# A change to a kernel

A Trainium2 kernel in raw Bass. Each change is traced through the code before it is run; then its result is given, and at the end why.

## The inputs

From the reference program:

~~~python
D_MODEL = 1024
BATCH = 1
SEQ = 128
DEPTH = 1
DEC_BATCH = 1
DEC_SEQ = 256
PAST_LEN = 128
GRID_W = 64
EPS = 1e-6
GLA_HEADS = 4
GLA_DK = 64
GLA_DV = 128
GLA_GATE_RANK = 16
GLA_GATE_NORM = 16.0
GLA_CHUNK = 32
GLA_KEY_W = GLA_HEADS * GLA_DK
GLA_VAL_W = GLA_HEADS * GLA_DV
MLA_HEADS = 4
Q_LORA = 256
KV_LORA = 128
NOPE_DIM = 64
ROPE_DIM = 32
V_DIM = 128
QK_DIM = NOPE_DIM + ROPE_DIM
MLA_OUT_W = MLA_HEADS * V_DIM
ROPE_THETA = 10000.0
ATTN_BLOCK = 128
MIX_W = GLA_VAL_W + MLA_OUT_W
IN_WIDTHS = (GLA_KEY_W, GLA_KEY_W, GLA_VAL_W, GLA_VAL_W, GLA_GATE_RANK, GLA_GATE_RANK, Q_LORA, KV_LORA, ROPE_DIM)
D_IN = sum(IN_WIDTHS)
N_EXPERTS = 64
TOP_K = 8
N_GROUPS = 8
TOPK_GROUPS = 4
D_EXPERT = 256
ROUTED_SCALE = 2.5
MOE_BLOCK = 128
kernel_name = 'hybrid_gla_mla_moe_diffusion_step'
~~~

The reference program's inputs, by name, type and shape:

~~~text
x_prompt: float32 [1, 128, 1024]
x_sample: float32 [1, 256, 1024]
c: float32 [1, 1024]
state_gla_fwd: float32 [1, 1, 4, 64, 128]
state_gla_bwd: float32 [1, 1, 4, 64, 128]
cache_mla_ckv: float32 [1, 1, 128, 128]
cache_mla_krope: float32 [1, 1, 128, 32]
c_ctx: float32 [1024]
w_ada: float32 [1, 1024, 6144]
b_ada: float32 [1, 6144]
g_norm1: float32 [1, 1024]
g_norm2: float32 [1, 1024]
w_in: float32 [1, 1024, 1984]
w_gk_fwd: float32 [1, 16, 256]
b_gk_fwd: float32 [1, 256]
w_gk_bwd: float32 [1, 16, 256]
b_gk_bwd: float32 [1, 256]
g_gla_out: float32 [1, 128]
g_q_lora: float32 [1, 256]
w_uq: float32 [1, 256, 384]
g_kv_lora: float32 [1, 128]
w_ukv: float32 [1, 128, 768]
g_qk_q: float32 [1, 96]
g_qk_k: float32 [1, 96]
w_out: float32 [1, 1024, 1024]
w_router: float32 [1, 1024, 64]
b_router: float32 [1, 64]
w_exp_gate: float32 [1, 64, 1024, 256]
w_exp_up: float32 [1, 64, 1024, 256]
w_exp_down: float32 [1, 64, 256, 1024]
w_sh_gate: float32 [1, 1024, 256]
w_sh_up: float32 [1, 1024, 256]
w_sh_down: float32 [1, 256, 1024]
~~~

## The kernel

This version passes the check below. Parts that the changes do not touch are left out, as marked.

~~~python
from contextlib import ExitStack
import numpy as np
import concourse.bass as bass
from concourse import mybir
F32 = mybir.dt.float32
F32R = mybir.dt.float32r
BF16 = mybir.dt.bfloat16
I32 = mybir.dt.int32
ALU = mybir.AluOpType
ACT = mybir.ActivationFunctionType
AX = mybir.AxisListType
P = 128
D = 1024
NC = D // P
NT = 3
TOK = NT * P
EPS = 1e-6
GH, GDK, GDV = 4, 64, 128
MH, NOPE, ROPE, VD = 4, 64, 32, 128
# ... lines 20 to 40 left out
def shape_constants():
    i = np.arange(P)
    ident = np.eye(P, dtype=np.float32)
    before = (i[:, None] <= i[None, :]).astype(np.float32)
    after = (i[:, None] >= i[None, :]).astype(np.float32)
# ... lines 46 to 66 left out
    first = quarter < np.where(wide, 3, 2)
    ranks = np.where(first, unit - 1, FREE - unit)
    ranks[0] = np.where(first[0], FREE, FREE + 1)
# ... lines 70 to 95 left out
for _n, _w in (("g_gla_out", GDV), ("g_q_lora", QL), ("g_kv_lora", KL), ("g_qk_q", QK), ("g_qk_k", QK), ("b_router", NE)):
# ... lines 97 to 101 left out
def rows_pc(w, n):
    return w.rearrange("(p c) n -> p c n", c=NC)
def build(nc, A, O):
    ctx = ExitStack()
    with ctx:
        base = (nc.sbuf_base + 63) // 64 * 64
        def at(name, off, shape, dt=F32):
            return nc.alloc_sbuf_tensor_at(name, shape, dt, offset=base + int(off * KB))
        def sem(name):
            return ctx.enter_context(nc.semaphore(name))
        keep = at("keep", 0, [P, KEEP_W])
        small = at("small", 2.5, [P, 600])
        x_sb = at("x_sb", 10, [P, NT, D])
        prob = at("prob", 10, [P, MH, TOK])
        cqT = at("cqT", 16, [P, 2, TOK])
        ckvnT = at("ckvnT", 19, [P, 4 * P])
        hT = at("hT", 22, [P, NC, TOK])
        probT = at("probT", 22, [P, MH, NT, P])
        prob0 = at("prob0", 28, [P, MH, P])
        prob0T = at("prob0T", 30, [P, MH, P])
        mixedT = at("mixedT", 156, [P, NC, 2 * P])
        mixed = at("mixed", 34, [P, NT, D])
        mla = at("mla", 46, [P, NT, QL + KL + ROPE])
        val = at("val", 50.875, [P, 4, MH, VD])
        key = at("key", 58.875, [P, 4, MH, QK])
        qry = at("qry", 64.875, [P, NT, MH, QK])
        keyT = at("keyT", 69.375, [QK, MH, 4 * P])
        qryT = at("qryT", 77.375, [QK, MH, TOK])
        tconst = at("tconst", 83.375, [P, CONST_W - KEEP_W - LATE_W])
        rows = at("rows", 87.25, [P, ROW_W])
        krope = at("krope", 90.25, [P, 4, ROPE])
        ckvn = at("ckvn", 90.75, [P, 4, KL])
# ... lines 134 to 137 left out
        w_g = at("w_g", 140, [P, NC, 512])
        w_out = at("w_out", 124, [P, NC, D])
# ... lines 140 to 144 left out
        state0 = at("state0", 118, [P, 2, 2, GDV])
        state1 = at("state1", 120, [P, 4, 2, GDV])
        ada1 = at("ada1", 156, [P, NC, 2, 512])
        ada2 = [at("ada2a", 156, [P, 2 * D]), at("ada2b", 179, [P, 2 * D])]
        w_uq = at("w_uq", 164, [P, 2, MH * QK])
        w_ukv = at("w_ukv", 167, [P, MH * (NOPE + VD)])
        modrow = at("modrow", 171, [P, 2, 512])
        g2m = at("g2m", 175, [P, 512])
        v_sb = at("v_sb", 187, [P, NT, GH * GDV])
        g_sb = at("g_sb", 193, [P, NT, GH * GDV])
        qkT = at("qkT", 199, [P, 4, TOK])
        stateP = at("stateP", 199, [P, 2, 2, GH, GDV])
        mod1 = at("mod1", 34, [P, 2, 256])
        sq = at("sq", 42, [P, D])
        sq2 = at("sq2", 34, [P, 4 * MH * QK])
        osq = at("osq", 20, [P, GH * GDV])
        ident, strict, ones = (keep[:, k * P:(k + 1) * P] for k in range(3))
        slotrow = keep[:, 3 * P:3 * P + PAIR]
        TCW, o = {}, 0
        for n, (_, w) in CW.items():
            if n not in KEEP + LATE:
                TCW[n] = (o, w)
                o += w
        def tc(n):
            return tconst[:, TCW[n][0]:TCW[n][0] + TCW[n][1]]
        def row(n):
            return rows[:, RW[n][0]:RW[n][0] + RW[n][1]]
# ... lines 172 to 196 left out
        ss2, v2, r2, t2 = sm(2, NT), sm(2, NT), sm(2, NT), sm(2, NT)
# ... lines 198 to 200 left out
        nmax, psum_p, rden = sm(NT, MH), sm(NT, MH), sm(NT, MH)
        gsm = sm(3, 12)
        gex = sm(3, 12)
        gtot = sm(2, NT)
        gqs = at("gqs", 9.0, [P, QK])
        ps = ctx.enter_context(nc.psum_tensor("ps", [P, 8, 512], F32))
        names = ("consts_in x_in cols_in w_mla_in w_qk_in w_v_in w_g_in w_u_in cache_in state_in brow_in bank0_zero modrow_zero "
                 "w_out_in silu_ready mod1_sb modT_done xn_ready h_ready xT_done xT_sb proj_done proj_sb "
# ... lines 209 to 215 stand in the diff
        gt1 = at("gt1", 164, [P, 2, D])
        add2 = at("add2", 172, [P, 2, D])
        mul2 = [at("mul2p", 16, [P, D]), at("mul2s", 180, [P, D])]
        xtmp = at("xtmp", 118, [P, D])
        w_router = at("w_router", 122, [P, NC, NE])
        x1 = at("x1", 46, [P, NT, D])
        sq3 = at("sq3", 186, [P, D])
        h2 = at("h2", 34, [P, NT, D])
        h2T = at("h2T", 62, [P, NC, TOK])
        xg = at("xg", 10, [P, 2, D])
        slot_row = at("slot_row", 9, [P, 2], I32)
        w_shgu = at("w_shgu", 94, [P, 2, NC, DE])
        w_shd = at("w_shd", 174, [P, 2, D])
        sh_sil = at("sh_sil", 61, [P, DE])
        sh_a = [at(f"sh_a{t}", 58 + t, [P, DE]) for t in range(NT)]
        sh_aT = [at(f"sh_aT{t}", (201, 202, 123)[t], [P, 2, P]) for t in range(NT)]
        acc = at("acc", 34, [P, NT, D])
# ... lines 233 to 239 left out
        raw_dn = [[at(f"raw_dn{k}{j}", ((110, 156), (164, 26))[k][j], [P, 2, D]) for j in range(2)] for k in range(2)]
        yhigh = at("yhigh", 124, [P, 2, D], F32R)
        ylow = at("ylow", 132, [P, 2, D], F32R)
        xs = at("xs", 62, [P, NC, PAIR])
        ys = at("ys", 70, [P, 2, D], F32R)
        yscaled = at("yscaled", 70, [P, 2, D])
# ... lines 246 to 258 left out
        gt2 = at("gt2", 18, [P, 2, D])
        h2_dram = nc.dram_tensor("h2_spill", [TOK, D], F32, kind="Internal").ap()
        mod_dram = nc.dram_tensor("mod_spill", [4, 2, D], F32, kind="Internal").ap()
# ... lines 262 to 295 left out
        names2 = ("x1_in w_router_in shgu_in shd_in late_in x1_ready sq_done h2_ready "
# ... lines 297 to 299 left out
                 "turned ast_ready y_done yh_done yl_done scat_done acc_done").split()
# ... lines 301 to 309 left out
                + ["A00", "A01", "kendT0", "kendT1", "U0", "U1", "p0T", "o0"] + [f"p1T{h}" for h in range(MH)]
                + ["A10", "A11", "pv0", "pv1", "o1", "mT00", "mT01"] + [f"p2T{h}" for h in range(MH)]
                + ["A20", "A21", "pv2", "mT10", "mT11", "o2", "mT20", "mT21"]
                + ["pos", "key", "tabR", "tabP", "tabG", "tabJ", "tabK", "start"])
        misc_no = {n: k for k, n in enumerate(misc)}
        act_misc = ("kendT0", "kendT1", "U0", "U1", "p0T")
        freed_no, freed_all = {}, 0
        for n in misc:
# ... lines 318 to 324 stand in the diff
        hr = [f"{n}{t}{x}" for t in range(NT) for n, x in (("h", 0), ("h", 1), ("r", ""))] \
            + [f"sa{t}" for t in range(NT)]
        hr_no = {n: k for k, n in enumerate(hr)}
        NADA = 16
        def mbank(n, w=512):
            return ps[:, 5 + misc_no[n] % 3, 0:w]
        def pbank(n, w=512):
            return ps[:, proj_no[n] % 4, 0:w]
# ... lines 333 to 348 left out
        def _(sp):
            def load(dst, src, s, n=16):
                sp.dma_start(dst, src).then_inc(S[s], n)
            load(keep[:, 0:P], A["c_keep"][:, 0:P], "consts_in")
            load(x_sb[:, 0, :], A["x_prompt"][0], "x_in")
            load(x_sb[:, 1:3, :], A["x_sample"][0].rearrange("(t p) d -> p t d", p=P), "x_in")
            load(cols[:, 0:44], A["c_cols"], "cols_in")
            w_ada = rows_pc(A["w_ada"][0], 6 * D)
            w_in = A["w_in"][0].rearrange("(c p) n -> p c n", p=P)
            low, high = slice(0, NC // 2), slice(NC // 2, NC)
            for h in range(2):
                for c in range(NC):
                    if h:
                        sp.wait_ge(S["ada1_used"], c + 1)
                    cols_ = w_ada[:, c, 0:2 * D].rearrange("p (j n) -> p j n", j=2)[:, :, h * 512:(h + 1) * 512]
                    sp.dma_start(ada1[:, c], cols_).then_inc(ada1_in[c], 16)
                if not h:
                    load(w_mla[:, low], w_in[:, low, 1536:1984], "w_mla_in")
            load(w_qk[:, low], w_in[:, low, 0:512], "w_qk_in")
            load(w_mla[:, high], w_in[:, high, 1536:1984], "w_mla2_in")
            load(w_qk[:, high], w_in[:, high, 0:512], "w_qk2_in")
            load(tconst[:], A["c_trunk"], "consts_in")
            load(keep[:, P:], A["c_keep"][:, P:], "consts_in")
            load(rows[:], A["c_rows"].partition_broadcast(P), "consts_in")
            load(wgk[:], A["c_wgk"], "consts_in")
            load(krope[:, 3, :], A["cache_mla_krope"][0, 0], "cache_in")
            load(ckvn[:, 3, :], A["cache_mla_ckv"][0, 0], "cache_in")
            load(w_v[:], w_in[:, :, 512:1024], "w_v_in")
            load(w_g[:], w_in[:, :, 1024:1536], "w_g_in")
            sp.wait_ge(S["ada1_used"], 2 * NC)
            load(w_uq[:], A["w_uq"][0].rearrange("(p c) n -> p c n", c=2), "w_u_in")
            load(w_ukv[:], A["w_ukv"][0], "w_u_in")
            bias = A["b_ada"][0:1, 2 * D:].rearrange("a (j n m) -> a j n m", n=4, m=512)
            sp.wait_ge(S["modrow_zero"], 1)
            for n in range(4):
                load(modrow[32 * n:32 * n + 2], bias[:, :, n].partition_broadcast(2), "brow_in")
            for n in range(2):
                load(g2m[32 * n:32 * n + 2], A["g_norm2"][0:1, n * 512:(n + 1) * 512].partition_broadcast(2), "brow_in")
            for k in range(NADA):
                j, c = k // NC, k % NC
# ... lines 389 to 394 stand in the diff
                    load(state0[:, 1], A["state_gla_bwd"][0, 0].rearrange("(b h) k v -> (h k) b v", h=2), "state_in")
# ... lines 396 to 408 stand in the diff
            for s in range(2):
                load(gt1[:, s], mod_dram[0, s:s + 1].partition_broadcast(P), "gt1_in")
            for s in range(2):
                load(add2[:, s], mod_dram[1, s:s + 1].partition_broadcast(P), "nm_in")
                load(mul2[s][:], mod_dram[2, s:s + 1].partition_broadcast(P), "nm_in")
            sp.wait_ge(S["misc_act"], 4)
            for d, name in ((0, "new_fwd"), (1, "new_bwd")):
                sp.dma_start(O[name][0, 0].rearrange("(b h) k v -> (h k) b v", h=2), state1[:, d]).then_inc(S["out_done"], 16)
            sp.wait_ge(S["misc_done"], misc_no["pv2"] + 1)
            sp.dma_start(x1[:, 1:3, :], A["x_sample"][0].rearrange("(t p) d -> p t d", p=P)).then_inc(S["x1_in"], 16)
            sp.wait_ge(S["misc_done"], misc_no["o2"] + 1)
            sp.wait_ge(S["out_done"], 64)
            sp.dma_start(w_router[:], rows_pc(A["w_router"][0], NE)).then_inc(S["w_router_in"], 16)
# ... lines 422 to 427 left out
            def gate_up_of(e):
                return A["c_gate_up"][e].rearrange("p (c n) -> p c n", c=NC)
            def down_of(e):
                return A["w_exp_down"][0, e].rearrange("(p c) n -> p c n", c=2)
# ... lines 432 to 434 left out
            sp.dma_start(w_shgu[:, 0], rows_pc(A["w_sh_gate"][0], DE)).then_inc(S["shgu_in"], 16)
            sp.dma_start(w_shgu[:, 1], rows_pc(A["w_sh_up"][0], DE)).then_inc(S["shgu_in"], 16)
            sp.dma_start(late[:], A["c_late"]).then_inc(S["late_in"], 16)
# ... lines 438 to 448 left out
            sp.dma_start(w_shd[:], A["w_sh_down"][0].rearrange("(p c) n -> p c n", c=2)).then_inc(S["shd_in"], 16)
# ... lines 450 to 484 left out
        def _(pe):
            def mm(out, l, r, first, last):
                return nc.tensor.matmul(out, l, r, start=first, stop=last)
# ... lines 488 to 495 left out
            def open_proj(n):
                k = proj_no[n]
                if k >= 4:
                    pe.wait_ge(S["proj_sb"], k - 3)
                return pbank(n)
            ada_next = [0]
            def ada(n=1):
                for _ in range(n):
                    k = ada_next[0]
                    if k >= NADA:
                        return
                    j, c = k // NC, k % NC
                    pe.wait_ge(ada2_in[k % 2], 16 * (k // 2 + 1))
                    if j and c == 0:
                        pe.wait_ge(S["ada2_sb"], j)
                    for n in range(4):
                        last = mm(ps[32 * n:32 * n + 2, 4, :], silu_c[:, c, :], ada2[k % 2][:, n * 512:(n + 1) * 512], c == 0, c == NC - 1)
                    last.then_inc(S["ada2_done"], 1)
                    ada_next[0] += 1
# ... lines 515 to 531 left out
            def token_rows(n, t, w, cs=range(NC)):
                o = (open_proj(n) if cs[0] == 0 else pbank(n))[:, 0:w.shape[2]]
                for c in cs:
                    if n == "mla0":
                        pe.wait_ge(S["h_ready"], c + 1)
                    last = mm(o, hT[:, c, t * P:(t + 1) * P], w[:, c, :], c == 0, c == NC - 1)
                if cs[-1] == NC - 1:
                    last.then_inc(S["proj_done"], 1)
            def qk_rows(k, cs=range(NC)):
                if cs[0] == 0 and k:
                    pe.wait_ge(S["lr_sb"], NT)
# ... lines 543 to 545 left out
                if cs[-1] == NC - 1:
                    last.then_inc(S["proj_done"], 1)
# ... lines 548 to 566 left out
            first, second = range(NC // 2), range(NC // 2, NC)
            pe.wait_ge(S["mod1_sb"], 1)
            token_rows("mla0", 0, w_mla, first)
# ... lines 570 to 572 left out
            token_rows("mla1", 1, w_mla, first)
            for c in range(3, 6):
                ada1_piece(1, c)
            token_rows("mla2", 2, w_mla, first)
# ... lines 577 to 581 left out
            qk_rows(0, first)
            pe.wait_ge(S["w_mla2_in"], 16)
            for t in range(NT):
                token_rows(f"mla{t}", t, w_mla, second)
            pe.wait_ge(S["w_qk2_in"], 16)
            for k in range(4):
                qk_rows(k, second if k == 0 else range(NC))
                if k == 0:
                    pe.wait_ge(S["lr_sb"], NT)
# ... lines 591 to 594 left out
                if k > 1:
                    ada()
                if k == 1:
# ... lines 598 to 614 left out
                    ada()
            pe.wait_ge(S["w_v_in"], 16)
            token_rows("v0", 0, w_v)
            ada(2)
# ... lines 619 to 624 left out
                        .then_inc(S["misc_done"], 1)
            pe.wait_ge(S["misc_sb"], freed_no["cqT1"])
            for t in range(NT):
                o = open_misc(f"qm{t}")
                for c in range(2):
                    last = mm(o[:, 0:MH * QK], cqT[:, c, t * P:(t + 1) * P], w_uq[:, c, :], c == 0, c == 1)
                last.then_inc(S["misc_done"], 1)
            ada()
            for t in (1, 2):
# ... lines 634 to 642 stand in the diff
                for t in range(4):
                    last = nc.tensor.transpose(o[0:QK, t * P:(t + 1) * P], key[:, t, h, :], ident)
                last.then_inc(S["misc_done"], 1)
            pe.wait_ge(S["qry_ready"], 1)
            for h in range(MH):
                o = open_misc(f"qryT{h}")
                for t in range(NT):
# ... lines 650 to 664 stand in the diff
                o = [open_misc(f"A{t}{par}") for par in range(2)]
                last = [None, None]
                for hh in range(2):
                    for d in range(2):
                        for par in range(2):
                            r = slice(par * GDK, (par + 1) * GDK)
                            last[par] = mm(o[par][:, (hh * 2 + d) * P:(hh * 2 + d + 1) * P],
                                           decay_m[r, d * 2 + hh, t * P:(t + 1) * P],
                                           decay_p[r, d * 2 + hh, t * P:(t + 1) * P], True, True)
                for par in range(2):
                    last[par].then_inc(S["misc_done"], 1)
            def gla_out(t):
                pe.wait_ge(S["attn_ready"], t + 1)
# ... lines 678 to 680 left out
                for h in range(GH):
                    oh = o[:, h * GDV:(h + 1) * GDV]
                    last = mm(oh, attn[:, h % 2, h // 2, 0, :], v_sb[:, t, h * GDV:(h + 1) * GDV], True, not t)
# ... lines 684 to 690 left out
                    pe.wait_ge(S["prob_ready"], 4 + (t - 1) * MH + h + 1)
                    for k in range(NT):
                        last = nc.tensor.transpose(o[:, k * P:(k + 1) * P], prob[:, h, k * P:(k + 1) * P], ident)
                    last.then_inc(S["misc_done"], 1)
            def prob_v(t):
                pe.wait_ge(S["misc_sb"], freed_no[f"p{t}T3"])
                o = open_misc(f"pv{t}")
                for h in range(MH):
# ... lines 699 to 705 stand in the diff
            for n in range(2):
                o = open_misc(f"kendT{n}")
# ... lines 708 to 713 stand in the diff
                o = open_misc(f"U{n}")
                for m in range(2):
                    k = 2 * n + m
                    for h in range(GH):
                        r = h % 2 * GDK
                        last = mm(o[r:r + GDK, (m * 2 + h // 2) * GDV:(m * 2 + h // 2 + 1) * GDV],
                                  kendT[:, k, h // 2, r:r + GDK], v_sb[:, combos[k][1], h * GDV:(h + 1) * GDV], True, True)
                last.then_inc(S["misc_done"], 1)
            pe.wait_ge(S["prob_ready"], 4)
            o = open_misc("p0T")
            for h in range(MH):
                last = nc.tensor.transpose(o[:, h * P:(h + 1) * P], prob0[:, h, :], ident)
# ... lines 726 to 731 stand in the diff
            for h in range(MH):
                last = mm(o[:, h * VD:(h + 1) * VD], prob0T[:, h, :], val[:, 0, h, :], True, True)
            last.then_inc(S["misc_done"], 1)
            def mixed_t(t):
                pe.wait_ge(S["mix_done"], t + 1)
                for n in range(2):
                    o = open_misc(f"mT{t}{n}")
                    for c in range(4):
                        last = nc.tensor.transpose(o[:, c * P:(c + 1) * P], mixed[:, t, 4 * n + c::NC], ident)
                    last.then_inc(S["misc_done"], 1)
            def out_half(t, n, cs=range(NC)):
                k = wo_no[f"wo{t}{n}"]
                if cs[0] == 0:
                    pe.wait_ge(S["misc_sb"], freed_no[f"mT{t}1"])
                    if k == 0:
                        pe.wait_ge(S["ada2_sb"], 2)
                    elif k < 3:
                        pe.wait_ge(S["proj_sb"], proj_no["s21"] + 1)
                    else:
# ... lines 751 to 756 stand in the diff
            def open_hr(n):
                k = hr_no[n]
                if k < 2:
                    pe.wait_ge(S["proj_sb"], len(proj))
                else:
                    pe.wait_ge(S["hr_sb"], k - 1)
                return hbank(n)
            def h2_t(t):
# ... lines 765 to 804 left out
            scores(2)
            gla_out(1)
            mixed_t(0)
            pe.wait_ge(S["w_out_in"], 16)
# ... lines 809 to 832 left out
            def gate_slots(first, bank=3):
                for k in range(first == 0, 2) if isinstance(first, int) else range(2):
                    for t in range(NT):
                        g = gmov[:, t, first + k, :] if isinstance(first, int) else gmov[:, t, bass.ds(first + k, 1), :].rearrange("p a b -> p (a b)")
# ... lines 837 to 902 left out
            def tokens_t(half, n, first=False):
                bank = 2 if first and n else 4 + 2 * half + n
# ... lines 905 to 1058 left out
        def _(act):
# ... lines 1060 to 1070 left out
            def take(n, out, w=512, rowsn=P, scale=None):
                act.wait_ge(S["proj_done"], proj_no[n] + 1)
                i = pbank(n, w)[0:rowsn]
                if scale is None:
                    nc.scalar.copy(out, i).then_inc(S["proj_sb"], 1)
                else:
                    nc.scalar.mul(out, i, scale).then_inc(S["proj_sb"], 1)
            nc.scalar.preload_act_table_set("natural_log_exp_and_others")
# ... lines 1079 to 1081 left out
            for t in range(NT):
                i = nc.scalar.activation(sq[:, 0:D], x_sb[:, t, :], ACT.Square, accum_out=ss1[:, t:t + 1])
# ... lines 1084 to 1089 left out
            for t in range(NT):
                act.wait_ge(S["proj_done"], proj_no[f"mla{t}"] + 1)
                nc.scalar.copy(lrM[:, t], pbank(f"mla{t}")[:, 0:32].unsqueeze(1).to_broadcast([P, 4, 32])).then_inc(S["lr_sb"], 1)
                nc.scalar.copy(mla[:, t, :], pbank(f"mla{t}")[:, 32:448]).then_inc(S["proj_sb"], 1)
            act.wait_ge(S["proj_sb"], NT)
# ... lines 1095 to 1098 left out
            root(v2, t2, r2)
            for k in range(2):
                take(f"qk{k}", qkT[:, k, :], TOK, P, GDK ** -0.5)
# ... lines 1102 to 1105 left out
            for k in range(2, 4):
                take(f"qk{k}", qkT[:, k, :], TOK)
            act.wait_ge(S["gate_d"], 1)
            nc.scalar.activation(gex, gsm, ACT.Exp, scale=1.0 / GATE_NORM).then_inc(S["decay_ready"], 1)
            nc.scalar.activation(decay_p[:], decay_m[:], ACT.Exp, scale=1.0 / GATE_NORM).then_inc(S["decay_ready"], 1)
            act.wait_ge(S["decay_ready"], 2)
            nc.scalar.activation(decay_m[:], decay_m[:], ACT.Exp, scale=-1.0 / GATE_NORM).then_inc(S["decay_ready"], 1)
            take("v0", v_sb[:, 0, :])
            root(vk, tk, rk)
# ... lines 1115 to 1121 stand in the diff
            act.wait_ge(S["max_ready"], 1)
            for h in range(MH):
                i = nc.scalar.activation(prob0[:, h, :], pbank("s0")[:, h * P:(h + 1) * P], ACT.Exp,
                                         bias=nmax[:, 0, h:h + 1], accum_out=psum_p[:, 0, h:h + 1])
                i.then_inc(S["prob_ready"], 1)
            act.wait_ge(S["prob_ready"], MH)
            act.sem_inc(S["proj_sb"], 1)
            def gla_copy(n, out):
                act.wait_ge(S["misc_done"], misc_no[n] + 1)
                nc.scalar.copy(out, mbank(n)).then_inc(S["misc_act"], 1)
            for t in (1, 2):
                if t == 2:
                    act.wait_ge(S["misc_done"], misc_no["p1T3"] + 1)
                for h in range(MH):
                    if t == 1 and h == 3:
                        for n in range(2):
                            gla_copy(f"kendT{n}", kendT[:, 2 * n:2 * n + 2].rearrange("p k b j -> p (k b j)"))
                    act.wait_ge(S["max_ready"], 1 + (t - 1) * MH + h + 1)
                    nc.scalar.activation(prob[:, h, :], pbank(f"s{t}{h}", TOK), ACT.Exp,
                                         bias=nmax[:, t, h:h + 1], accum_out=psum_p[:, t, h:h + 1])\
                        .then_inc(S["prob_ready"], 1)
                    act.wait_ge(S["prob_ready"], MH + (t - 1) * MH + h + 1)
                    act.sem_inc(S["proj_sb"], 1)
                if t == 1:
# ... lines 1146 to 1152 stand in the diff
                    act.wait_ge(S["x1_half"], 1)
                    nc.scalar.activation(sq3[:, 0:512], x1[:, t, 0:512], ACT.Square, accum_out=ssa).then_inc(S["sq_half"], 1)
                h = slice(512 if t == 2 else 0, D)
                act.wait_ge(S["x1_ready"], t + 1)
                nc.scalar.activation(sq3[:, h], x1[:, t, h], ACT.Square, accum_out=ss3[:, t:t + 1]).then_inc(S["sq_done"], 1)
                act.wait_ge(S["sq_done"], t + 1)
                root(v3[:, t:t + 1], t3[:, t:t + 1], r3[:, t:t + 1])
            def h2_take(t):
                for n in range(1 if t == 2 else 2):
# ... lines 1162 to 1169 left out
            def shared_silu(t):
# ... lines 1171 to 1173 left out
                nc.scalar.activation(sh_sil[:], wbank(f"sg{t}")[:, 0:DE], ACT.Silu).then_inc(S["sh_sil_ready"], 1)
# ... lines 1175 to 1194 left out
            def silu(p, half):
# ... lines 1196 to 1198 left out
                nc.scalar.activation(sil[:], ps[:, 0, 0:DE], ACT.Silu).then_inc(S["silu_done"], 1)
# ... lines 1200 to 1253 left out
        def _(dve):
# ... lines 1255 to 1268 left out
            def take(n):
                dve.wait_ge(S["misc_done"], misc_no[n] + 1)
                return mbank(n)
            def freed(i):
                i.then_inc(S["misc_sb"], 1)
            def mod_rows(j):
                dve.wait_ge(S["ada2_done"], NC * (j + 1))
                dve.wait_ge(S["brow_in"], 16 * 6)
                m = modrow[0:98, j]
                last = V.tensor_tensor(m, m, ps[0:98, 4, :], ALU.add)
                if j:
                    own(last)
                    for n in range(2):
                        m = modrow[32 * n:32 * n + 2, 1]
                        last = V.scalar_tensor_tensor(m, m, 1.0, g2m[32 * n:32 * n + 2], ALU.add, ALU.mult)
                        own(last) if not n else None
                last.then_inc(S["ada2_sb"], 1)
# ... lines 1286 to 1292 left out
            V.tensor_scalar(v1, ss1, 1.0 / D, EPS, ALU.mult, ALU.add).then_inc(S["rn_in"], 1)
# ... lines 1294 to 1317 left out
            own(V.tensor_scalar(v2[:, 0, :], ss2[:, 0, :], 1.0 / QL, EPS, ALU.mult, ALU.add))
            V.tensor_scalar(v2[:, 1, :], ss2[:, 1, :], 1.0 / KL, EPS, ALU.mult, ALU.add).then_inc(S["rn_in"], 1)
            dve.wait_ge(S["rn_in"], 2)
            i = take("lrT")
            freed(V.tensor_copy(lrT[:], i[:, 0:TOK]))
            root(v2, t2, r2)
# ... lines 1324 to 1332 left out
            dve.wait_ge(S["proj_done"], proj_no["mla2"] + 1)
            for k in range(4):
                i = take(f"z{k}")
                freed(V.tensor_scalar(decay_m[:, k, :], i[:, 0:TOK], gkcol[:, k:k + 1], None, ALU.add))
            i = take("ckvT")
            freed(V.tensor_copy(ckvnT[:], i))
            for c in range(2):
                i = take(f"cqT{c}")
# ... lines 1341 to 1359 left out
            V.tensor_scalar(gsm[:, 1, 6:12].unsqueeze(2), seg_p[:, 6:12, mid:mid + 1], -1.0, None, ALU.mult)
            V.tensor_tensor(seg_m, seg_p, seg_p[:, :, mid:mid + 1].to_broadcast([P, 12, P]), ALU.subtract)\
                .then_inc(S["gate_d"], 1)
            for t in range(4):
                for n in range(2):
                    i = take(f"kv{t}{n}")[:, 0:384].rearrange("p (h w) -> p h w", w=NOPE + VD)
                    V.tensor_copy(key[:, t, 2 * n:2 * n + 2, 0:NOPE], i[:, :, 0:NOPE])
                    freed(V.tensor_copy(val[:, t, 2 * n:2 * n + 2, :], i[:, :, NOPE:]))
# ... lines 1368 to 1374 stand in the diff
                V.tensor_tensor(decay_p[:, 2 * d:2 * d + 2, :], decay_p[:, 2 * d:2 * d + 2, :], qkT[:, 0:2, :], ALU.mult)
                last = V.tensor_tensor(decay_m[:, 2 * d:2 * d + 2, :], decay_m[:, 2 * d:2 * d + 2, :], qkT[:, 2:4, :], ALU.mult)
            last.then_inc(S["qe_ready"], 1)
            def qk_norm(z, n, ss, v, t, r, gain, first):
                w = z[:].rearrange("p t h w -> p (t h) w")
                q = sq2[:, 0:n * MH * QK].rearrange("p (a w) -> p a w", w=QK)
# ... lines 1381 to 1386 stand in the diff
                for k in range(2):
                    rot = z[:, 1 + k, :, NOPE:]
                    c = tc("cos")[:, k * ROPE:(k + 1) * ROPE].unsqueeze(1).to_broadcast([P, MH, ROPE])
                    s = tc("sin")[:, k * ROPE:(k + 1) * ROPE].rearrange("p (a b i) -> p a b i", a=2, b=2)
                    a = sq2[:, 0:MH * ROPE].rearrange("p (h w) -> p h w", h=MH)
                    b = sq2[:, MH * ROPE:2 * MH * ROPE].rearrange("p (h w) -> p h w", h=MH)
                    b4 = b.rearrange("p h (a b i) -> p h a b i", a=2, b=2)
                    r4 = rot.rearrange("p h (a b i) -> p h a b i", a=2, b=2)
# ... lines 1395 to 1405 left out
            for h in range(MH):
                i = take(f"keyT{h}")
                freed(V.tensor_copy(keyT[:, h, :], i[0:QK, :]))
            for h in range(MH):
                i = take(f"qryT{h}")
# ... lines 1411 to 1418 left out
                k = d * 6 + b * 3 + t
                return gex[:, kind, k:k + 1]
            dve.wait_ge(S["state_in"], 32)
            dve.wait_ge(S["zero_ready"], 1)
            for d in range(2):
                near = 1 if d == 0 else 2
                for b in range(2):
                    for hh in range(2):
# ... lines 1427 to 1433 stand in the diff
            def maxima(t, heads=range(MH)):
                for h in heads:
                    dve.wait_ge(S["proj_done"], proj_no[f"s{t}{h}"] + 1)
                    V.tensor_reduce(nmax[:, t, h:h + 1], pbank(f"s{t}{h}", TOK), AX.X, ALU.max, negate=True)\
                        .then_inc(S["max_ready"], 1)
            def gla_masks(t):
                if t:
                    dve.wait_ge(S["misc_done"], misc_no[f"o{t - 1}"] + 1)
                m = tc("before")[:, 0:1]
                for par in range(2):
                    i = take(f"A{t}{par}").rearrange("p (a d j) -> p a d j", a=2, d=2)
                    masks = tconst[:, TCW["before"][0]:TCW["before"][0] + 2 * P].rearrange("p (d j) -> p d j", d=2)
                    freed(V.tensor_tensor(attn[:, par], i, masks.unsqueeze(1).to_broadcast([P, 2, 2, P]), ALU.mult))
            def gla_take(t):
                i = take(f"o{t}")
                freed(V.tensor_copy(mixed[:, t, 0:512], i))
            def prob_take(t):
                if t == 2:
                    dve.wait_ge(S["misc_done"], misc_no["pv1"] + 1)
                for h in range(MH):
                    i = take(f"p{t}T{h}")
                    freed(V.tensor_copy(probT[:, h].rearrange("p k q -> p (k q)"), i[:, 0:TOK]))
            def pv_take(t):
                dve.wait_ge(S["prob_ready"], MH + t * MH)
                own(V.reciprocal(rden[:, t, :], psum_p[:, t, :]))
                i = take(f"pv{t}").rearrange("p (h w) -> p h w", h=MH)
                freed(V.tensor_tensor(mixed[:, t, 512:].rearrange("p (h w) -> p h w", h=MH), i,
                                      rden[:, t, :].unsqueeze(2).to_broadcast([P, MH, VD]), ALU.mult))
            def mix_a(t):
                dve.wait_ge(S["misc_sb"], freed_no[f"o{t}"])
                own(V.tensor_tensor(osq[:], mixed[:, t, 0:512], mixed[:, t, 0:512], ALU.mult))
                own(V.tensor_reduce(sso[:, t, :], osq[:].rearrange("p (h w) -> p h w", h=GH), AX.X, ALU.add))
                V.tensor_scalar(vo[:, t], sso[:, t], 1.0 / GDV, EPS, ALU.mult, ALU.add).then_inc(S["rn_in"], 1)
            def mix_b(t):
                root(vo[:, t], to[:, t], ro[:, t])
                dve.wait_ge(S["mix_ready"], t + 1)
                dve.wait_ge(S["misc_sb"], freed_no[f"pv{t}"])
                og = mixed[:, t, 0:512].rearrange("p (h w) -> p h w", h=GH)
                own(V.tensor_tensor(og, og, ro[:, t, :].unsqueeze(2).to_broadcast([P, GH, GDV]), ALU.mult))
                V.tensor_tensor(mixed[:, t, 0:512], mixed[:, t, 0:512], g_sb[:, t, :], ALU.mult).then_inc(S["mix_done"], 1)
            def mixed_take(t):
# ... lines 1475 to 1482 stand in the diff
            def far_state(d):
                near, far = (1, 2) if d == 0 else (2, 1)
                for b in range(2):
                    own(V.scalar_tensor_tensor(state1[:, 2 + d, b, :], state0[:, d, b, :], g(2, d, b, near), state1[:, 2 + d, b, :],
                                               ALU.mult, ALU.add))
                    for hh in range(2):
                        r = slice(hh * GDK, (hh + 1) * GDK)
                        last = V.tensor_scalar(stateP[r, far - 1, d, 2 * b + hh, :], state1[r, 2 + d, b, :], g(0, d, b, far)[r], None, ALU.mult)
# ... lines 1491 to 1498 left out
            maxima(2, range(2))
            gla_take(1)
            mixed_take(0)
            maxima(2, range(2, MH))
# ... lines 1503 to 1510 left out
            def residual(t, ns=range(2)):
                s = min(t, 1)
                for n in ns:
# ... lines 1514 to 1525 left out
                    if t == 2:
                        V.tensor_tensor(h2[:, t, h], x1[:, t, h], mul2[s][:, h], ALU.mult).then_inc(S["xm_ready"], 1)
            def norm2(t):
                s = min(t, 1)
                r = r3[:, t:t + 1]
                if t == 2:
                    dve.wait_ge(S["sq_half"], 1)
                    own(V.tensor_scalar(va, ssa, 1.0 / D, EPS, ALU.mult, ALU.add))
                dve.wait_ge(S["sq_done"], t + 1)
                V.tensor_scalar(v3[:, t:t + 1], ss3[:, t:t + 1], 1.0 / D, va if t == 2 else EPS, ALU.mult, ALU.add).then_inc(S["rn_in"], 1)
# ... lines 1536 to 1540 left out
                own(V.scalar_tensor_tensor(h2[:, t], x1[:, t], r, mul2[s][:], ALU.mult, ALU.mult))
# ... lines 1542 to 1623 left out
            i = take("pos")
            freed(V.scalar_tensor_tensor(posp, i[:, 0:NT * NE].rearrange("p (t e) -> p t e", t=NT), 1.0, picked, ALU.add, ALU.mult))
            i = take("key")
# ... lines 1627 to 1632 left out
            i = take("tabR")
# ... lines 1634 to 1650 left out
            i = take("tabP")
# ... lines 1652 to 1658 left out
            i = take("tabG")
# ... lines 1660 to 1669 left out
            i = take("tabJ")
# ... lines 1671 to 1678 left out
            freed(gates(take("tabK"), 0, NMAIN))
# ... lines 1680 to 1704 left out
            i = take("start")
# ... lines 1706 to 1860 left out
        def _(pool):
# ... lines 1862 to 1865 left out
            pool.wait_ge(S["proj_sb"], proj_no["mla2"] + 1)
            for t in range(NT):
                i = G.tensor_copy(krope[:, t, :], mla[:, t, QL + KL:])
                i.then_inc(S["pool_chain"], 1)
            pool.wait_ge(S["pool_chain"], NT)
            for t in range(4):
                i = G.tensor_copy(key[:, t, :, NOPE:], krope[:, t, :].unsqueeze(1).to_broadcast([P, MH, ROPE]))
                i.then_inc(S["pool_chain"], 1)
            pool.wait_ge(S["pool_chain"], NT + 4)
            pool.sem_inc(S["krope_ready"], 1)
# ... lines 1876 to 1882 stand in the diff
            for t in range(NT):
                pool.wait_ge(S["misc_sb"], freed_no[f"A{t}1"])
                G.tensor_tensor(attn[:, :, :, 0], attn[:, :, :, 0], attn[:, :, :, 1], ALU.add).then_inc(S["attn_ready"], 1)
            def gather(p):
                pool.wait_ge(S["row_ready"], p + 1)
                pool.sem_inc(S["row_taken"], 1)
                for half in range(2):
                    G.indirect_dma_start(xg[:, half], None, h2_dram, bass.IndirectOffsetOnAxis(ap=slot_row[:, half:half + 1], axis=0),
                                         bounds_check=TOK - 1, oob_is_err=False)\
                        .then_inc(xg_in[half], 16)
            pool.wait_ge(S["h2_ready"], 1)
            G.memset(xg[:], 0.0).then_inc(S["pool_chain"], 1)
            pool.wait_ge(S["pool_chain"], NT + 5)
            pool.wait_ge(S["h2_out"], 16 * NT)
# ... lines 1897 to 1912 left out
_OUTS = [("y_prompt", (1, P, D)), ("y_sample", (1, 2 * P, D)), ("new_fwd", (1, 1, GH, GDK, GDV)),
         ("new_bwd", (1, 1, GH, GDK, GDV)), ("new_ckv", (1, 1, P, KL)), ("new_krope", (1, 1, P, ROPE))]
_WHOLE = ("x_prompt", "x_sample", "state_gla_fwd", "state_gla_bwd", "cache_mla_ckv", "cache_mla_krope", "w_ada", "b_ada",
          "g_norm2", "w_in", "w_uq", "w_ukv", "w_out", "w_router", "w_exp_down", "w_sh_gate",
          "w_sh_up", "w_sh_down")
def kernel(**inputs):
# ... lines 1919 to 1926 left out
    arrays["c_cols"] = _np.ascontiguousarray(_np.concatenate(
        [pc(a["c_ctx"]), pc(a["c"][0]), cp(a["g_norm1"][0]), cp(a["b_ada"][0, 0:D]), cp(a["b_ada"][0, D:2 * D]),
# ... lines 1929 to 1943 left out
    A = {n: nc.dram_tensor(f"in_{n}", v.shape, _mybir.dt.from_np(v.dtype), kind="ExternalInput").ap()
         for n, v in arrays.items()}
    O = {n: nc.dram_tensor(f"out_{n}", s, _mybir.dt.float32, kind="ExternalOutput").ap() for n, s in _OUTS}
    build(nc, A, O)
    r = _run(nc, [{f"in_{n}": v for n, v in arrays.items()}], core_ids=[0])
    return tuple(r.results[0][f"out_{n}"] for n, _ in _OUTS)
~~~

## The check

Each version is built for the chip and then run in the instruction-level simulator with its race detector on. The run must end, and the outputs must be finite and agree with the reference within bounds. A version can fail by a data race, a semaphore race, a deadlock, NaN or inf, wrong values, a read of memory that it has not written, or a refusal by the build. The simulator fills memory that was never written with NaN and refuses most reads of bytes that still belong to an earlier tile.

## Change 1, to the kernel above

~~~diff
--- before.py
+++ after.py
@@ -209,7 +209,7 @@
                  "ada1_used misc_done misc_sb misc_act rn_in rn_ln rn_out cqn_ready ckv_ready gate_e gate_l gate_d "
                  "decay_ready qe_ready kend_ready smp_ready krope_ready key_ready qry_ready max_ready prob_ready "
                  "silu_g mix_ready ada2_done ada2_sb dve_chain act_chain pool_chain out_done zero_ready w_mla2_in w_qk2_in mod_cols mod_out gt1_in nm_in x10_in wo_done wo_sb hr_done hr_sb "
-                 "mix_done lr_sb attn_ready").split()
+                 "mix_done lr_sb attn_ready w_out2_in g2_act").split()
         S = {n: sem(n) for n in names}
         ada1_in = [sem(f"ada1_in{k}") for k in range(NC)]
         ada2_in = [sem(f"ada2_in{k}") for k in range(2)]
@@ -318,7 +318,7 @@
             freed_all += n not in act_misc
             freed_no[n] = freed_all
         proj = ([f"mla{t}" for t in range(NT)] + [f"qk{k}" for k in range(4)] + [f"v{t}" for t in range(NT)]
-                + [f"g{t}" for t in range(NT)] + ["s0"] + [f"s{t}{h}" for t in (1, 2) for h in range(MH)])
+                + ["g0", "g1", "s0"] + [f"s1{h}" for h in range(MH)] + ["g2"] + [f"s2{h}" for h in range(MH)])
         proj_no = {n: k for k, n in enumerate(proj)}
         wo = [f"wo{t}{n}" for t in range(NT) for n in range(2)] + [f"sg{t}" for t in range(NT)]
         wo_no = {n: k for k, n in enumerate(wo)}
@@ -389,6 +389,9 @@
                 if k > 1:
                     sp.wait_ge(S["ada2_done"], k - 1)
                 sp.dma_start(ada2[k % 2][:], w_ada[:, c, (2 + 2 * j) * D:(4 + 2 * j) * D]).then_inc(ada2_in[k % 2], 16)
+                if k == 12:
+                    sp.wait_ge(S["proj_done"], proj_no["v2"] + 1)
+                    load(w_out[:, low], rows_pc(A["w_out"][0], D)[:, low], "w_out_in")
                 if k == 7:
                     sp.wait_ge(S["proj_done"], proj_no["qk3"] + 1)
                     load(state0[:, 0], A["state_gla_fwd"][0, 0].rearrange("(b h) k v -> (h k) b v", h=2), "state_in")
@@ -396,13 +399,13 @@
                     sp.wait_ge(S["ckv_ready"], 1)
                     sp.dma_start(O["new_ckv"][0, 0], ckvn[:, 0, :]).then_inc(S["out_done"], 16)
                     sp.dma_start(O["new_krope"][0, 0], mla[:, 0, QL + KL:]).then_inc(S["out_done"], 16)
-            sp.wait_ge(S["proj_done"], proj_no["g2"] + 1)
-            load(w_out[:], rows_pc(A["w_out"][0], D), "w_out_in")
             sp.wait_ge(S["ada2_sb"], 2)
             for j in range(2):
                 for n in range(4):
                     sp.dma_start(mod_dram[2 * j + n // 2, :, n % 2 * 512:(n % 2 + 1) * 512], modrow[32 * n:32 * n + 2, j])\
                         .then_inc(S["mod_out"], 16)
+            sp.wait_ge(S["proj_done"], proj_no["g2"] + 1)
+            load(w_out[:, high], rows_pc(A["w_out"][0], D)[:, high], "w_out2_in")
             sp.wait_ge(S["out_done"], 32)
             load(x1[:, 0, :], A["x_prompt"][0], "x10_in")
             sp.wait_ge(S["mod_out"], 16 * 8)
@@ -634,9 +637,8 @@
                 token_rows(f"v{t}", t, w_v)
                 ada(2)
             pe.wait_ge(S["w_g_in"], 16)
-            for t in range(2):
-                token_rows(f"g{t}", t, w_g)
-                ada(2)
+            token_rows("g0", 0, w_g)
+            ada(2)
             pe.wait_ge(S["key_ready"], 1)
             for h in range(MH):
                 o = open_misc(f"keyT{h}")
@@ -650,15 +652,14 @@
                     last = nc.tensor.transpose(o[0:QK, t * P:(t + 1) * P], qry[:, t, h, :], ident)
                 last.then_inc(S["misc_done"], 1)
             ada()
-            token_rows("g2", 2, w_g)
-            ada()
+            token_rows("g1", 1, w_g)
             pe.wait_ge(S["misc_sb"], freed_no["qryT3"])
             o = open_proj("s0")
             for h in range(MH):
                 last = mm(o[:, h * P:(h + 1) * P], qryT[:, h, 0:P], keyT[:, h, 0:P], True, True)
             last.then_inc(S["proj_done"], 1)
-            def scores(t):
-                for h in range(MH):
+            def scores(t, heads=range(MH)):
+                for h in heads:
                     o = open_proj(f"s{t}{h}")
                     mm(o[:, 0:TOK], qryT[:, h, t * P:(t + 1) * P], keyT[:, h, P:], True, True).then_inc(S["proj_done"], 1)
             def gla_scores(t):
@@ -699,7 +700,8 @@
                     for k in range(NT):
                         last = mm(o[:, h * VD:(h + 1) * VD], probT[:, h, k, :], val[:, 1 + k, h, :], k == 0, k == NT - 1)
                 last.then_inc(S["misc_done"], 1)
-            scores(1)
+            scores(1, range(3))
+            ada()
             pe.wait_ge(S["qe_ready"], 1)
             gla_scores(0)
             pe.wait_ge(S["kend_ready"], 1)
@@ -708,6 +710,9 @@
                 for m in range(4):
                     last = nc.tensor.transpose(o[:, m * P:(m + 1) * P], kend[:, 2 * n + m // 2, m % 2, :], ident)
                 last.then_inc(S["misc_done"], 1)
+            ada(2)
+            scores(1, (3,))
+            token_rows("g2", 2, w_g, range(4))
             pe.wait_ge(S["misc_act"], 2)
             pe.wait_ge(S["proj_sb"], proj_no["v2"] + 1)
             for n in range(2):
@@ -726,6 +731,7 @@
             last.then_inc(S["misc_done"], 1)
             gla_out(0)
             prob_t(1)
+            token_rows("g2", 2, w_g, range(4, NC))
             gla_scores(1)
             pe.wait_ge(S["misc_act"], 5)
             o = open_misc("pv0")
@@ -751,6 +757,8 @@
                         pe.wait_ge(S["wo_sb"], k - 2)
                 o = wbank(f"wo{t}{n}")
                 for c in cs:
+                    if k == 0 and c == 4:
+                        pe.wait_ge(S["w_out2_in"], 16)
                     last = mm(o, mixedT[:, c, t % 2 * P:(t % 2 + 1) * P], w_out[:, c, n * 512:(n + 1) * 512], c == 0, c == NC - 1)
                 if cs[-1] == NC - 1:
                     last.then_inc(S["wo_done"], 1)
@@ -1115,7 +1123,7 @@
             take("v1", v_sb[:, 1, :])
             root(vq, tq, rq)
             take("v2", v_sb[:, 2, :])
-            for t in range(NT):
+            for t in range(2):
                 act.wait_ge(S["proj_done"], proj_no[f"g{t}"] + 1)
                 nc.scalar.activation(g_sb[:, t, :], pbank(f"g{t}"), ACT.Silu).then_inc(S["proj_sb"], 1)
             nc.scalar.preload_act_table_set("natural_log_exp_and_others")
@@ -1146,7 +1154,11 @@
                     for n in range(2):
                         gla_copy(f"U{n}", state1[:, 2 * n:2 * n + 2].rearrange("p k b j -> p (k b j)"))
                     gla_copy("p0T", prob0T[:].rearrange("p h q -> p (h q)"))
+                    take("g2", g_sb[:, 2, :])
                 root(vo[:, t - 1], to[:, t - 1], ro[:, t - 1])
+            act.wait_ge(S["proj_sb"], proj_no["g2"] + 1)
+            nc.scalar.activation(g_sb[:, 2, :], g_sb[:, 2, :], ACT.Silu).then_inc(S["g2_act"], 1)
+            nc.scalar.preload_act_table_set("natural_log_exp_and_others")
             root(vo[:, 2], to[:, 2], ro[:, 2])
             def norm2(t):
                 if t == 2:
@@ -1368,7 +1380,6 @@
             for t in range(NT):
                 i = take(f"qm{t}")
                 freed(V.tensor_copy(qry[:, t].rearrange("p h w -> p (h w)"), i[:, 0:MH * QK]))
-            mod_rows(0)
             dve.wait_ge(S["decay_ready"], 3)
             dve.wait_ge(S["proj_sb"], proj_no["qk3"] + 1)
             for d in range(2):
@@ -1381,6 +1392,8 @@
                 own(V.tensor_tensor(q, w, w, ALU.mult))
                 own(V.tensor_reduce(ss.rearrange("p t h -> p (t h)"), q, AX.X, ALU.add))
                 V.tensor_scalar(v, ss, 1.0 / QK, EPS, ALU.mult, ALU.add).then_inc(S["rn_in"], 1)
+                if first:
+                    mod_rows(0)
                 root(v, t, r)
                 own(V.tensor_tensor(w, w, r.rearrange("p t h -> p (t h)").unsqueeze(2).to_broadcast([P, n * MH, QK]), ALU.mult))
                 own(V.tensor_tensor(w, w, gain.unsqueeze(1).to_broadcast([P, n * MH, QK]), ALU.mult))
@@ -1427,7 +1440,6 @@
                         r = slice(hh * GDK, (hh + 1) * GDK)
                         last = V.tensor_scalar(stateP[r, near - 1, d, 2 * b + hh, :], state0[r, d, b, :], g(0, d, b, near)[r], None, ALU.mult)
             own(last)
-            mod_rows(1)
             dve.wait_ge(S["proj_done"], proj_no["s0"] + 1)
             V.tensor_reduce(nmax[:, 0, :], pbank("s0").rearrange("p (h k) -> p h k", h=MH), AX.X, ALU.max, negate=True)\
                 .then_inc(S["max_ready"], 1)
@@ -1475,8 +1487,10 @@
                 for n in range(2):
                     i = take(f"mT{t}{n}").rearrange("p (c j) -> p c j", c=4)
                     freed(V.tensor_copy(mixedT[:, 4 * n:4 * n + 4, t % 2 * P:(t % 2 + 1) * P], i))
-            maxima(1)
+            maxima(1, range(3))
             gla_masks(0)
+            maxima(1, (3,))
+            mod_rows(1)
             gla_take(0)
             prob_take(1)
             dve.wait_ge(S["misc_act"], 4)
@@ -1876,7 +1890,10 @@
             pool.wait_ge(S["qe_ready"], 1)
             G.memset(stateP[:], 0.0).then_inc(S["zero_ready"], 1)
             for t in range(NT):
-                pool.wait_ge(S["proj_sb"], proj_no[f"g{t}"] + 1)
+                if t == 2:
+                    pool.wait_ge(S["g2_act"], 1)
+                else:
+                    pool.wait_ge(S["proj_sb"], proj_no[f"g{t}"] + 1)
                 gw = g_sb[:, t, :].rearrange("p (h w) -> p h w", h=GH)
                 G.tensor_tensor(gw, gw, row("g_gla_out").unsqueeze(1).to_broadcast([P, GH, GDV]), ALU.mult)\
                     .then_inc(S["mix_ready"], 1)
~~~

### Trace

1. The hunks in order.
 - Names: adds semaphores `w_out2_in` and `g2_act`.
 - `proj`: g2 moves from 12 to 17; s0 becomes 12 and s10 to s13 become 13 to 16.
 - SP, k == 12: loads the low half of `w_out` after v2.
 - SP, later: loads the high half after g2, on `w_out2_in`, behind the `modrow` spills.
 - PE: g1 moves behind qryT; g2 is split around U/p0T/o0/p1T; s13 and three `ada` trips move.
 - PE `out_half`: waits `w_out2_in` at c == 4 of wo00.
 - ACT: Silu for g0 and g1 only; g2 is copied raw after p0T, and its Silu follows the t loop with `g2_act`.
 - DVE: `mod_rows(0)` goes into `qk_norm`; `mod_rows(1)` goes behind `maxima(1, (3,))`.
 - Pool: the gate multiply for t == 2 waits `g2_act`.

2. Numbering and banks. Banks are `proj_no % 4`: g0 2, g1 3, s0 0, s10 1, s11 2, s12 3, s13 0, g2 1, s20 2, s21 3, s22 0, s23 1. PE completion order is mla, qk, v, g0, g1, s0, s10, s11, s12, s13, g2, s2x, the same as the list. ACT frees in the same order: 12 after g1, 13 after s0, 14 to 17 for s1x, 18 for g2. The total stays 22, so s21 + 1 = 20 and `len(proj)` keep their values.

3. Does the split g2 group lose its partial sum? Bank 1 opens with start at c = 0 and continues at c = 4. Between the halves PE writes U0, U1, p0T, o0 and p1T, all through `open_misc` into banks 5 to 7. The Trainium skill's PSUM page says a starting matmul clears bits in its own bank and quadrants only, so bank 1 keeps its bits. Opening waits `proj_sb` >= 14, which follows the s10 exp that read bank 1. Sound.

4. `w_out` halves. The tensor is 32 KiB at 124: low 124 to 140, high 140 to 156. `w_g` is 16 KiB at 140, and the high load waits for g2. The low load waits `proj_done` >= 10, after v2. The address of `w_v` is on a left-out line, as are other possible tenants; nothing printed places a later reader in 124 to 140. c = 4 is the first slice of the high half, and the new PE wait sits before it; later PE reads follow in order.

5. `ada` count. Removed trips: 2 + 1. Added trips: 1 + 2. The sum is unchanged, and chunk 16 is issued before s13. `mod_rows(1)` runs after `maxima(1, (3,))`, so its wait for 16 is preceded on PE by everything it needs. SP's added wait at k == 12 is only for v2, which PE issues without needing chunk 13 on the printed counts.

6. Can `mod_rows(0)` inside `qk_norm` block? Chunk k = 8 waits `ada2_sb` >= 1. DVE reaches the new spot after the qm takes, `decay_ready` 3 and the key squares. ACT's three decay exps stand before `take("v0")`, so they need no later PE product. The call sites passing `first` are left out; with it true once, the wait is met.

7. DVE and ACT around s13. ACT copies kendT at t = 1, h = 3 before waiting `max_ready` 5. It needs `max_ready` 4 for h = 2, which `maxima(1, range(3))` provides. DVE then takes A00/A01, then s13, which PE issues after kendT1. s13 waits `proj_sb` 13, given after the s0 exps. No cycle among these three engines.

8. The Pool hunk. The printed Pool lines are consecutive:
 `for t in range(NT):` with `if t == 2: pool.wait_ge(S["g2_act"], 1)`, the gate multiply and `mix_ready`;
 and only after this loop, `for t in range(NT): pool.wait_ge(S["misc_sb"], freed_no[f"A{t}1"])` with the attn add and `.then_inc(S["attn_ready"], 1)`.
 Trip 0 waits `proj_sb` 11, trip 1 waits 12; both are met by ACT's first two Silus. Trip 2 holds Pool until ACT issues the g2 Silu. Question: does that Silu depend on anything Pool has yet to do?

9. Followed on ACT. `g2_act` is raised after the whole `for t in (1, 2)` loop. Inside trip t = 1 stands `take("g2", g_sb[:, 2, :])`, which waits `proj_done` >= 18. ACT cannot pass it before PE finishes g2.

10. Followed on PE. The 18th `proj_done` increment comes from `token_rows("g2", 2, w_g, range(4, NC))`; the first half has `cs[-1]` = 3 and raises nothing. Before the second half stand `gla_out(0)` and `prob_t(1)`. `gla_out(0)` begins with `pe.wait_ge(S["attn_ready"], 1)`. The only printed increment of `attn_ready` is Pool's attn add, behind the trip-2 wait of step 8.

11. The cycle with values. Pool waits `g2_act` 1 (is 0). ACT, having copied kendT and exponentiated s13 (`proj_sb` 17), copies U0, U1 and p0T, then waits `proj_done` 18 (is 17). PE waits `attn_ready` 1 (is 0). Pool's adds come later in its own stream. The Trainium skill's PSUM page calls the GpSimd queue strict FIFO, so the first attn add cannot overtake the blocked gate multiply. In the kernel before the change, trip 2 waited for a g2 projected before s0, with no dependence on `attn_ready`. DVE cannot break the ring either: `gla_take(0)` waits for o0, which PE has not produced.

12. Might another printed increment open the ring? `g2_act` has one incrementer, on ACT; even a raw copy of g2 would still be behind `gla_out(0)` on PE. Left-out lines 678 to 680 lie inside `gla_out`, after its wait. Pool lines 1876 to 1884 leave no gap between the two loops.

13. Remaining place, briefly. The in-place Silu on `g_sb[:, 2, :]` is preceded by a wait on the copy's `proj_sb` 18 and followed by `g2_act`, so its data order is sound, but it is never reached.

14. Forecast weighing. Steps 2 to 7 yield no earlier failure on the printed lines. The Pool–ACT–PE ring is certain on every schedule, since each link is a wait in program order. The run is expected to stop there, with PE held at `gla_out(0)`.

Verdict before the run: it deadlocks (chance of passing: 3 in 100).

### Result

The version deadlocked.

~~~text
DeadlockException: Deadlock detected!
simulate(): machine quiescent with 24 timeline(s) still parked — deadlock:
  core 0 I-1180: parked on SemWait { wait: SyncWait { sync_type: semaphore, id: 166, ant_name: Some("attn_ready"), wait_mode: sem_ge_imm, wait_value: Some(1), wait_reg: None }, receive_overhead_ns: 12 }
  core 0 I-252: parked on SemWait { wait: SyncWait { sync_type: semaphore, id: 121, ant_name: Some("proj_done"), wait_mode: sem_ge_imm, wait_value: Some(18), wait_reg: None }, receive_overhead_ns: 0 }
  core 0 I-3327: parked on SemWait { wait: SyncWait { sync_type: semaphore, id: 121, ant_name: Some("proj_done"), wait_mode: sem_ge_imm, wait_value: Some(18), wait_reg: None }, receive_overhead_ns: 8 }
  core 0 I-3955: parked on SemWait { wait: SyncWait { sync_type: semaphore, id: 124, ant_name: Some("misc_done"), wait_mode: sem_ge_imm, wait_value: Some(35), wait_reg: None }, receive_overhead_ns: 7 }
[cut]
~~~

## Trying a fix

Steps 8 to 11 found this ring. `attn_ready` 1 in I-1180 is PE's wait in `gla_out(0)`; `proj_done` 18 in I-252 and I-3327 fits SP and ACT waiting for g2. I-3955's `misc_done` 35 is likely DVE's o0. Pool's `g2_act` wait is probably cut.

~~~diff
--- before.py
+++ after.py
@@ -1890,5 +1890,5 @@
             pool.wait_ge(S["qe_ready"], 1)
             G.memset(stateP[:], 0.0).then_inc(S["zero_ready"], 1)
-            for t in range(NT):
+            def gate_mul(t):
                 if t == 2:
                     pool.wait_ge(S["g2_act"], 1)
@@ -1898,7 +1898,10 @@
                 G.tensor_tensor(gw, gw, row("g_gla_out").unsqueeze(1).to_broadcast([P, GH, GDV]), ALU.mult)\
                     .then_inc(S["mix_ready"], 1)
+            for t in range(2):
+                gate_mul(t)
             for t in range(NT):
                 pool.wait_ge(S["misc_sb"], freed_no[f"A{t}1"])
                 G.tensor_tensor(attn[:, :, :, 0], attn[:, :, :, 0], attn[:, :, :, 1], ALU.add).then_inc(S["attn_ready"], 1)
+            gate_mul(2)
             def gather(p):
                 pool.wait_ge(S["row_ready"], p + 1)
~~~

All attn adds now precede the `g2_act` wait. Placement after only the first add would still block: ACT's `root(vo[:, 1])` precedes `g2_act` and needs o1, hence `attn_ready` 2. The third `mix_ready` is first needed by `mix_b(2)`, after o2. Counts and space stay equal. The remaining risk is a race in the later `w_out` halves, or a second wait on left-out lines that the deadlock hid. Chance of passing: 85 in 100.

The patched version read memory that it had not written, or went out of bounds.

~~~text
RuntimeError: Attempt to read data for sbuf tensor hT_55 (id: 12) accessed memory that's potentially conflicting with
  - prob0_57 (line 109, 
~~~

### A second try, on top of the first

The run reached a read beyond the first deadlock, so that ring is gone and a fault it hid now shows: `hT` is read where `prob0` owns bytes; the message is cut after that. `hT` spans 22 to 34 KiB at 1.5 KiB per slice. `prob0` at 28 covers slices 4 and 5, `prob0T` at 30 covers slices 5 and 6. ACT fills `prob0` after s0 and `prob0T` after p0T, yet the change reads slices 4 to 7 for g2 after `prob_t(1)`. Both tiles need other bytes. KiB 16 to 20 are free of `cqT` and `ckvnT` by then, and `mul2p` loads only after g2. That load must also follow pv0, the last reader of `prob0T`. `probT`, at 22 to 28, is the same kind of overlay, but it is written after the first half of g2.

~~~diff
--- before.py
+++ after.py
@@ -118,6 +118,6 @@
         hT = at("hT", 22, [P, NC, TOK])
         probT = at("probT", 22, [P, MH, NT, P])
-        prob0 = at("prob0", 28, [P, MH, P])
-        prob0T = at("prob0T", 30, [P, MH, P])
+        prob0 = at("prob0", 16, [P, MH, P])
+        prob0T = at("prob0T", 18, [P, MH, P])
         mixedT = at("mixedT", 156, [P, NC, 2 * P])
         mixed = at("mixed", 34, [P, NT, D])
@@ -412,4 +412,5 @@
             for s in range(2):
                 load(gt1[:, s], mod_dram[0, s:s + 1].partition_broadcast(P), "gt1_in")
+            sp.wait_ge(S["misc_done"], misc_no["pv0"] + 1)
             for s in range(2):
                 load(add2[:, s], mod_dram[1, s:s + 1].partition_broadcast(P), "nm_in")
~~~

Each tile is 2 KiB, so both fit in 16 to 20 and leave slices 4 to 7 of `hT` whole. The new SP wait precedes only loads that pv0 does not need, so it should close no ring. The main risk is a tenant on left-out lines, in 16 to 20 or in the rest of `hT`, 32 to 34, or a later race in the halves of `w_out` that no run has reached. Chance of passing: 78 in 100.

The patched version passed the check.

The run confirms that the ring and the overlap are gone; the patched version was not run on a chip. Both faults are cured, not merely quieted. The third gate multiply now also follows all three attn adds, and the `add2` and `mul2` loads, with every load and store that SP issues after them, follow pv0. That the pv0 wait is needed is read from the code. That nothing on left-out lines uses KiB 16 to 20 was a guess, which the run did not contradict.

## Why change 1 failed

The first rule comes from the code: each engine meets its waits in program order, and no other printed line can supply the missing increments before these waits. Before the change, g2 was projected before s0, so Pool's gate loop could stand ahead of the attn adds. On a chip the ring would hang too: the Trainium skill's page on hangs names unsatisfiable semaphore waits as a cause.

The second rule is that an overlay may be written only after the last read of the bytes below it. The offsets give the overlap, and the order on PE gives the last read. `prob0` and `prob0T` were laid over `hT` on the footing that g2 was finished before s0, and that order protected the slices of `hT` that g2 reads. Nothing printed would stop that read on a chip: probabilities would be multiplied into g2. After the move, `mul2p` is the next tenant of the same bytes. PE's 18th `proj_done` comes before pv0, so the wait for g2 does not protect `prob0T`, and the wait for pv0 does.

The trace in hindsight. The forecast was right. Steps 8 to 11 decided it. Step 6 rested on left-out call sites; the later pass settles that doubt for the simulator.

SP's wait for g2, named in step 4, hangs on the ring without being part of it. The trace omitted a second fault. Step 3 followed the split g2 group through its PSUM bank but not through its input: the slices of `hT` that the second half reads were already overlaid. The first run never reached that read, and the next one stopped at the overlap. The patched version moves both tiles and passes.

To carry over. When a projection is split or moved later, follow every consumer's wait through the other engines' program order, including unrelated work queued behind it. Also recheck which tiles overlay its input before the new last read, and when such a tile is moved, which tile takes its new bytes next.
